# A change to a kernel

A Trainium2 kernel in Tile for eight cores. Each change is traced through the code before it is run; then its result is given, and at the end why.

## The inputs

From the reference program:

~~~python
D_MODEL = 1024
BATCH = 1
SEQ = 1024
DEPTH = 1
D_PLE = 256
D_FF = 2816
MLSTM_HEADS = 4
MLSTM_HEAD_DIM = 128
MLSTM_WIDTH = MLSTM_HEADS * MLSTM_HEAD_DIM
GMLP_HEADS = 4
GMLP_HEAD_DIM = 128
GMLP_WIDTH = GMLP_HEADS * GMLP_HEAD_DIM
MIX_WIDTH = MLSTM_WIDTH + GMLP_WIDTH
CHUNK = 128
CONV_WIDTH = 4
N_NORMS = 8
EPS = 1e-6
IN_COLS = 4 * MLSTM_WIDTH + 2 * MLSTM_HEADS + 2 * GMLP_WIDTH
kernel_name = "hybrid_mlstm_gmlp_macaron_block"
_first_inputs = setup_float32
_narrow_inputs = setup_float32
~~~

The reference program's inputs, by name, type and shape, before any split over the cores:

~~~text
x: bfloat16 [1, 1024, 1024]
p: bfloat16 [1, 1, 1024, 256]
ffn1_gu: bfloat16 [1, 1024, 5632]
ffn1_down: bfloat16 [1, 2816, 1024]
ffn2_gu: bfloat16 [1, 1024, 5632]
ffn2_down: bfloat16 [1, 2816, 1024]
w_in: bfloat16 [1, 1024, 3080]
conv_w: bfloat16 [1, 4, 1024]
conv_b: bfloat16 [1, 1024]
b_if: bfloat16 [1, 8]
mh_norm_g: bfloat16 [1, 512]
gmlp_ln_g: bfloat16 [1, 512]
gmlp_ln_b: bfloat16 [1, 512]
w_spatial: bfloat16 [1, 4, 128, 128]
b_spatial: bfloat16 [1, 4, 128]
w_out: bfloat16 [1, 1024, 1024]
w_ple: bfloat16 [1, 256, 1024]
w_ple_gate: bfloat16 [1, 1024, 1024]
norm_g: bfloat16 [1, 8, 1024]
~~~

## The kernel

This version passes the check below. Parts that the changes do not touch are left out, as marked.

~~~python
import functools
import numpy as np
import ml_dtypes
import concourse.bass as bass
from concourse import mybir
from concourse.kernels.custom_comms.operand import DstId, remote_transfer
from concourse.libnrt import PhysicalAddress, get_dma_mask_from_physical, logical_to_physical_core_id
F32 = mybir.dt.float32
BF = mybir.dt.bfloat16
A = mybir.AluOpType
AF = mybir.ActivationFunctionType
P = 128
EPS = 1e-6
NEG = -1e30
HID = 1408
QK = 128.0 ** -0.5
HALVES = (slice(0, 512), slice(512, 1024))
def input_shard_spec():
    return {"p": (None, None, ("hbm", "core_a", "core_b"), None)}
@functools.cache
def _phys(parity):
    return [logical_to_physical_core_id(c, parity, trn_type="TRN2") for c in range(128)]
def _route(arm, rank):
    me = arm.logical
    ph = _phys(arm.node_id_4 & 1)
    to = ph[me - me % 8 + rank]
    mask = get_dma_mask_from_physical(ph[me], to)
    return DstId(rid=arm.pa.rid, pnc=PhysicalAddress.from_phys(to).pnc), mask
def _tables():
    i = np.arange(P)
    ident = np.eye(P)
    ones = np.ones((P, P))
    upper = (i[:, None] <= i[None, :]).astype(np.float64)
    f32 = np.concatenate([ident, ones, upper], 1).astype(np.float32)
    neg_ts = np.where(i[None, :] > i[:, None], NEG, 0.0)
    bf = np.concatenate([ident, ones, neg_ts], 1).astype(ml_dtypes.bfloat16)
    pair = np.arange(8)[:, None] // 2
    before = np.arange(4)[None, :] < pair
    core = np.concatenate([np.where(before, 0.0, NEG), before * 1.0, (pair == 0) * 1.0, (pair > 0) * 1.0], 1)
    return f32, bf, core.astype(np.float32)
def kernel(tc, ins, outs):
# ... lines 42 to 47 left out
    SYNC = mybir.DependencyInfo(mybir.DependencyClass.Sync, mybir.DependencyReason.DATA)
    with (
        tc.sbuf_pool(name="const", bufs=1) as cp,
        tc.sbuf_pool(name="wts", bufs=1) as wp,
        tc.sbuf_pool(name="act", bufs=1) as ap_,
        tc.sbuf_pool(name="rot", bufs=2) as rp,
        tc.sbuf_pool(name="one", bufs=1) as r1,
        tc.psum_pool(name="ps", bufs=1) as pp,
    ):
        tasks = {}
        V = {}
        E_PE, E_ACT, E_DVE, E_POOL = "pe", "act", "dve", "pool"
        def T(name, eng, dur, deps, fn, alloc=None, free=(), tset=None, net=0.0, at=0.0):
            assert name not in tasks, name
            tasks[name] = dict(name=name, eng=eng, dur=dur, deps=list(deps), fn=fn, alloc=alloc, free=list(free), tset=tset, net=net, at=at, bonus=bonus[0])
        bonus = [0.0]
        BUFS = {"a": 4, "b": 4, "sg_a": 2, "sg_b": 2, "snd_a": 1, "snd_b": 1, "y_a": 1, "y_b": 1, "yg_a": 1, "yg_b": 1}
        def place():
            def hop(a, b):
                return 0.17 if a != b else 0.12 if a == E_DVE else 0.03
            succ = {n: [] for n in tasks}
            for n, t in tasks.items():
# ... lines 70 to 94 left out
            ready = {n for n in tasks if not left[n]}
            index = {n: i for i, n in enumerate(tasks)}
            def earliest(n):
                t = tasks[n]
# ... lines 99 to 142 left out
        def psum(tag, shape, dt=F32):
            return pp.tile(shape, dt, name="bank", tag=f"bank_{tag}", bufs=BUFS[tag])
        def rot(tag, shape, dt, name):
            return (rp if name in ("sg", "dg") else r1).tile(shape, dt, name=name, tag=f"{name}_{tag}")
        recv1 = [ap_.tile([P, 1024], BF, name=f"recv1_{t}") for t in range(2)]
        recv3 = [ap_.tile([P, 1024], BF, name=f"recv3_{t}") for t in range(2)]
        recv5 = ap_.tile([P, 1024], BF, name="recv5")
        halo_in = [ap_.tile([P, 8, 8, 3], BF, name=f"halo_in{t}") for t in range(2)]
        stat_in = [ap_.tile([P, 8, 6], F32, name=f"stat_in{t}") for t in range(2)]
        st_in = [ap_.tile([P, 8, 2, 129], BF, name=f"st_in{t}") for t in range(2)]
        shared = [*recv1, *recv3, recv5, *halo_in, *stat_in, *st_in]
        j_sp = nc.sync.partition_id()
        j_dv = nc.vector.partition_id()
        j_pe = nc.tensor.partition_id()
        j_pl = nc.gpsimd.partition_id()
        jj = j_sp % 2
        seen = cp.tile([P, 16], BF, name="seen")
        nc.vector.memset(seen[:], 0.0)
        seen2 = cp.tile([P, 2], BF, name="seen2")
# ... lines 162 to 164 left out
        rows = cp.tile([P, P], BF, name="rows")
        nc.vector.memset(rows[:], 0.0)
        nc.scalar.dma_start(out=rows[0:64, :], in_=ins["norm_g"][0].rearrange("n (k c) -> (n k) c", c=P))
        cbf = cp.tile([P, 3 * P], BF, name="cbf")
# ... lines 169 to 174 left out
        def load(dst, src, us, limit=0):
            ins_ = nc.sync.dma_start(out=dst, in_=src)
            if limit and len(loads) >= limit:
                tc.add_manual_dep(ins_.ins, loads[-limit].ins.name, SYNC, reason="few loads in flight")
            loads.append(ins_)
            clock[0] += us
            return clock[0] + 0.8
        CH = [(c * 256, 256 if c < 5 else 128) for c in range(6)]
        def load_gu(gu, c, limit=0):
            gv = gu[0].rearrange("(k p) n -> p k n", p=P)
            o, w = CH[c]
            wt = wp.tile([P, 8, 2, w], BF, name=f"gu{c}")
            for s in range(2):
                for ks in (slice(0, 4), slice(4, 8)) if limit else (slice(0, 8),):
                    at = load(wt[:, ks, s, :], gv[:, ks, bass.ds(jj * HID + (s * 2816 + o), w)], 0.95 if limit else 1.6, limit)
            return wt, at
        def load_dn(down, c, limit=0):
            kk = 2 if c < 5 else 1
            wt = wp.tile([P, kk, 1024], BF, name=f"dn{c}")
            dv = down[0, bass.ds(jj * HID + c * 256, kk * P), :].rearrange("(k p) n -> p k n", p=P)
            for k in [slice(i, i + 1) for i in range(kk)] if limit else [slice(0, kk)]:
                at = load(wt[:, k, :], dv[:, k, :], 0.95 if limit else 0.8 * kk, limit)
            return wt, at
        x_sb = [ap_.tile([P, 1024], BF, name=f"x{t}") for t in range(2)]
        def load_x(t):
            return load(x_sb[t][:], ins["x"][0, bass.ds((j_sp // 2) * P + t * 512, P), :], 0.8)
        x_at = [load_x(0)]
        w1 = [load_gu(ins["ffn1_gu"], 0)]
        x_at.append(load_x(1))
        w1.append(load_gu(ins["ffn1_gu"], 1))
        cf = cp.tile([P, 3 * P], F32, name="cf")
        identf, onesf, upperf = (cf[:, i * P:(i + 1) * P] for i in range(3))
        corem = cp.tile([P, 10], F32, name="corem")
        bif = cp.tile([P, 2, 2], BF, name="bif")
        lnb_bc = cp.tile([P, 256], BF, name="lnb_bc")
        bsp = cp.tile([1, 2, P], BF, name="bsp")
        cbr = cp.tile([1, 2, 256], BF, name="cbr")
        wsp = cp.tile([P, 2, P], BF, name="wsp")
        p_sb = cp.tile([P, 256], BF, name="p_sb")
        gbc = {n: cp.tile([P, 1024], BF, name=f"gbc{n}", tag=f"gbc{n % 4}") for n in (1, 3, 5, 7)}
# ... lines 215 to 224 left out
        load(bif[:], ins["b_if"].rearrange("o (g h) -> o g h", g=2)[:, :, bass.ds(jj * 2, 2)].partition_broadcast(P), 0.05)
        load(corem[:], t_core[bass.ds(j_sp, 1), :].partition_broadcast(P), 0.05)
        w1.append(load_gu(ins["ffn1_gu"], 3))
        cf_at = load(cf[:], t_f32[:, :], 0.6)
# ... lines 229 to 235 left out
        w_if = wp.tile([P, 8, 2, 2], BF, name="w_if")
        for s in range(2):
            wif_at = load(w_if[:, :, s, :], wi[:, :, bass.ds(jj * 2 + (2048 + 4 * s), 2)], 0.5, 3)
        w_qk = wp.tile([P, 8, 512], BF, name="wa")
        w_ou = wp.tile([P, 8, 512], BF, name="wb")
        w_vv = wp.tile([P, 8, 512], BF, name="wc")
# ... lines 242 to 247 left out
        w_o = wp.tile([P, 4, 1024], BF, name="w_o")
# ... lines 249 to 256 left out
        w_pl = wp.tile([P, 2, 1024], BF, name="w_pl", tag="wc")
# ... lines 258 to 260 left out
        for h in range(2):
            wt = wp.tile([P, 8, 512], BF, name=("wa", "wb")[h])
            wpg_at.append(load(wt[:], gview[:, :, h * 512:(h + 1) * 512], 3.5, 2))
            w_pg.append(wt)
        neghalf = cp.tile([P, 4], F32, name="neghalf")
        nc.vector.memset(neghalf[:], -0.5)
        euler = cp.tile([P, 16], F32, name="euler")
        nc.vector.memset(euler[:], float(np.e))
        one4 = cp.tile([P, 4], F32, name="one4")
        nc.vector.memset(one4[:], 1.0)
        vt = [ap_.tile([P, 2, 130], BF, name=f"vt{t}") for t in range(2)]
# ... lines 272 to 275 left out
        cols_g = cp.tile([P, 64], F32, name="cols_g")
        nc.vector.tensor_copy(cols_g[:], gT_ps[:])
        def rsqrt_into(r, s):
            nc.gpsimd.tensor_tensor(r, s, neghalf[:, 0:r.shape[-1]], A.pow)
        def exp_small(r, s, n):
            nc.gpsimd.tensor_tensor(r, euler[:, 0:n], s, A.pow)
        def gcol(n):
            return cols_g[:, n * 8:(n + 1) * 8]
# ... lines 284 to 288 left out
        hT1, hT2 = (ap_.tile([P, 11, 2 * P], BF, name=f"hT{i}", tag="hT") for i in (1, 2))
        aT, xnT, fT = ([ap_.tile([P, 8, 3 + P], BF, name=f"{n}{t}", tag=f"T{t}") for t in range(2)] for n in ("aT", "xnT", "fT"))
        eT = ap_.tile([P, 8, 3 + P], BF, name="eT", tag="T0")
        h1 = [ap_.tile([P, 1024], BF, name=f"h1_{t}") for t in range(2)]
        h2 = ap_.tile([P, 2, 1024], BF, name="h2")
        h3 = ap_.tile([P, 1024], BF, name="h3", tag="x0")
        pw = ap_.tile([P, 1024], BF, name="pw", tag="x1")
        cols = cp.tile([P, 20], F32, name="cols")
        cdiag = cp.tile([P, 4, 4, P], BF, name="cdiag")
        mhg, lng = cols[:, 16:18], cols[:, 18:20]
        wsT = cp.tile([P, 2, P], BF, name="wsT")
        Bc = cp.tile([P, 2, P], F32, name="Bc")
        pT = cp.tile([P, 2, P], BF, name="pT")
        fin_sb = ap_.tile([P, 1024], BF, name="fin", tag="h1_0")
        with tc.collective(replica_groups=[list(range(8))], shared_outs=[s[:] for s in shared], sems=28) as cc:
            sems, sent, engines = list(cc.sems), [], set()
            def pair_send(dst, src):
                sem, gone = sems.pop(0), sems.pop()
                sent.append((gone, src))
                for arm in tc.SwitchCoreId([mybir.EngineType.Pool], n=256):
                    to, mask = _route(arm, arm.logical % 8 ^ 1)
                    cc.remote_dma_fused([remote_transfer(dst_ids=[to], dma_engine_mask=mask, remote_sem=sem.sem, src=src, dst=dst)], local_sem=gone)
                    engines.add(mask.bit_count())
                cc.wait_inc(sem, 16, acquire=[dst])
            def sends_done():
                (n,) = engines
                while sent:
                    gone, src = sent.pop(0)
                    cc.wait_inc(gone, n, acquire_for_writing=[src], block_collective=True)
            def broadcast(dst, src, dims):
                sem = sems.pop(0)
                inc = cc.remote_dma_broadcast_einops(dst, src, remote_sem=sem, repeat=f"R p {dims} -> S p R {dims}")
                cc.wait_inc(sem, inc, acquire=[dst])
            def t_rms(pre, tag, src, deps, gain=1.0):
                def square(h):
                    if h == 0:
                        V[pre, "ss"] = rot(tag, [P, 2], F32, "ss_" + pre)
                    junk = rot(tag, [P, 512], BF, "junk")
                    nc.scalar.activation(junk[:], src()[:, HALVES[h]], AF.Square, scale=1 / (32 * gain), accum_out=V[pre, "ss"][:, h:h + 1])
                def total():
                    V[pre, "r"] = r = rot(tag, [P, 2], F32, "r_" + pre)
                    nc.vector.tensor_scalar(r[:, 0:1], V[pre, "ss"][:, 0:1], V[pre, "ss"][:, 1:2], EPS / gain ** 2, A.add, A.add)
                def power():
                    rsqrt_into(V[pre, "r"][:, 1:2], V[pre, "r"][:, 0:1])
                T(pre + "sq0", E_ACT, 0.62, deps[0], lambda: square(0))
                T(pre + "sq1", E_ACT, 0.62, [*deps[1], pre + "sq0"], lambda: square(1))
                T(pre + "sum", E_DVE, 0.13, [pre + "sq0", pre + "sq1"], total)
                T(pre + "pow", E_POOL, 0.52, [pre + "sum"], power)
            def t_normT(pre, tag, src, deps, g, dst):
                t_rms(pre, tag, src, deps)
                def diag():
                    V[pre, "dg"] = rot(tag, [P, P], BF, "dg")
                    nc.vector.tensor_scalar(V[pre, "dg"][:], ident, V[pre, "r"][:, 1:2], None, A.mult)
                def trans(q):
                    V[pre, "ps", q] = ps = psum(tag, [P, 4, P])
                    for k in range(4):
                        kk = q * 4 + k
                        nc.tensor.matmul(ps[:, k, :], lhsT=src()[:, kk * P:(kk + 1) * P], rhs=V[pre, "dg"][:], start=True, stop=True)
                def evac(q):
                    gs = gcol(g)[:, q * 4:(q + 1) * 4].unsqueeze(2).broadcast_to([P, 4, P])
                    nc.vector.tensor_tensor(dst[:, q * 4:(q + 1) * 4, :], V[pre, "ps", q][:], gs, A.mult)
                T(pre + "dg", E_DVE, 0.16, [pre + "pow"], diag)
                for q in range(2):
# ... lines 352 to 354 left out
            def t_post(pre, tag, y, ydeps, g, resid, h_out, y_from, gain):
                t_rms(pre, tag, y, ydeps, gain)
                def gain_(h):
                    if h == 0:
                        V[pre, "yg"] = rot(tag, [P, 1024], BF, "yg")
                    nc.vector.tensor_tensor(V[pre, "yg"][:, HALVES[h]], y()[:, HALVES[h]], gbc[g][:, HALVES[h]], A.mult)
                def add(h):
                    sl = HALVES[h]
                    nc.vector.scalar_tensor_tensor(h_out[:, sl], V[pre, "yg"][:, sl], V[pre, "r"][:, 1:2], resid(sl), A.mult, A.add)
                for h in range(2):
                    T(pre + f"yg{h}", E_DVE, 0.335, [*ydeps[h], *([pre + "yg0"] if h else [])], lambda h=h: gain_(h), alloc=None if h else f"yg_{tag}")
                for h in range(2):
                    T(pre + f"ad{h}", E_DVE, 0.66, [pre + "pow", pre + f"yg{h}"], lambda h=h: add(h), free=[y_from, pre + "yg0"])
                return [[pre + "ad0"], [pre + "ad1"]]
            def t_rows(name, tag, lhs, rhs, nk, h, deps, ats, pieces):
                k0 = 0
                for i, n in enumerate(pieces):
                    def mm(i=i, k0=k0, n=n):
                        if i == 0:
                            V[name] = psum(tag, [P, 512])
                        for k in range(k0, k0 + n):
                            nc.tensor.matmul(V[name][:], lhsT=lhs(k), rhs=rhs(k, h), start=(k == 0), stop=(k == nk - 1))
                    T(name + str(i), E_PE, 0.263 * n, [*deps, *([name + str(i - 1)] if i else [])], mm, alloc=tag if i == 0 else None, at=ats[k0 + n - 1])
                    k0 += n
                return name + str(len(pieces) - 1)
            def t_reduce(pre, tag, lhs, rhs, nk, deps, ats, pieces, recv):
                for h in range(2):
                    last = t_rows(pre + f"mm{h}_", tag, lhs, rhs, nk, h, deps, ats, pieces)
                    sl = HALVES[h]
                    def copy(h=h, sl=sl):
                        if h == 0:
                            V[pre, "snd"] = rot(tag, [P, 1024], BF, "snd")
                        nc.scalar.activation(V[pre, "snd"][:, sl], V[pre + f"mm{h}_"][:], AF.Copy)
                    def send(sl=sl):
                        pair_send(recv[:, sl], V[pre, "snd"][:, sl])
                    def add(h=h, sl=sl):
                        if h == 0:
                            V[pre, "y"] = rot(tag, [P, 1024], BF, "y")
                        nc.vector.tensor_tensor(V[pre, "y"][:, sl], V[pre + f"mm{h}_"][:], recv[:, sl], A.add)
                    T(pre + f"cp{h}", E_ACT, 0.48, [last, *([pre + "cp0"] if h else [])], copy, alloc=None if h else f"snd_{tag}")
                    T(pre + f"sd{h}", E_POOL, 1.0, [pre + f"cp{h}", *([pre + "sd0"] if h else [])], send, net=0.2)
                    T(pre + f"y{h}", E_DVE, 0.6, [pre + f"sd{h}", *([pre + "y0"] if h else [])], add, alloc=None if h else f"y_{tag}", free=[pre + f"mm{h}_0"])
                T(pre + "wt", E_POOL, 0.1, [pre + "y1"], sends_done, free=[pre + "cp0"])
                return lambda: V[pre, "y"], [[pre + "y0"], [pre + "y1"]]
            def t_gu(pre, tag, xT, xdeps, ws, dst):
                out = []
                for u in range(6):
                    n = 2 if u < 5 else 1
                    wt, at = ws[u]
                    name = f"{pre}gu{u}_"
                    parts = [(s, mi) for s in range(2) for mi in range(n)]
                    for i, (s, mi) in enumerate(parts):
                        def mm(i=i, s=s, mi=mi, n=n, wt=wt, name=name):
                            if i == 0:
                                V[name] = psum(tag, [P, 2, n, P])
                            for k in range(8):
                                nc.tensor.matmul(V[name][:, s, mi, :], lhsT=wt[:, k, s, mi * P:(mi + 1) * P], rhs=xT[:, k, 3:3 + P], start=(k == 0), stop=(k == 7))
                        T(name + str(i), E_PE, 0.53, [*xdeps, *([name + str(i - 1)] if i else [])], mm, alloc=tag if i == 0 else None, at=at)
                    def sig(n=n, name=name):
                        V[name, "s"] = sg = rot(tag, [P, 2, P], F32, "sg")
                        nc.scalar.activation(sg[:, 0:n, :], V[name][:, 0], AF.Sigmoid)
                    def mul(n=n, name=name):
                        sg = V[name, "s"]
                        nc.vector.tensor_tensor(sg[:, 0:n, :], sg[:, 0:n, :], V[name][:, 0], A.mult)
                    def mul2(n=n, name=name, u=u):
                        nc.vector.tensor_tensor(dst(2 * u, n), V[name, "s"][:, 0:n, :], V[name][:, 1], A.mult)
                    T(name + "sg", E_ACT, 0.05 + 0.11 * n, [name + str(n - 1)], sig, tset="sig", alloc=f"sg_{tag}")
                    T(name + "m", E_DVE, 0.07 + 0.135 * n, [name + "sg"], mul)
# ... lines 423 to 425 left out
            def c_rows():
                V["rT"] = psum("b", [P, 20], BF)
                nc.tensor.transpose(V["rT"][:], rows[64:84, :], ident[64:84, 64:84])
            T("c_rows", E_PE, 0.07, [], c_rows, alloc="b", at=rows_at)
            T("c_cols", E_DVE, 0.09, ["c_rows"], lambda: nc.vector.tensor_copy(cols[:], V["rT"][:]), free=["c_rows"])
            def c_diag(m):
                for tap in range(4):
                    c = m * 4 + tap
                    nc.gpsimd.tensor_scalar(cdiag[:, m, tap, :], ident, cols[:, c:c + 1], None, A.mult)
            for m in range(4):
                T(f"cdiag{m}", E_POOL, 2.3, ["c_cols"], lambda m=m: c_diag(m))
            def c_ws():
                V["wsT"] = psum("b", [P, 2, P], BF)
                for g in range(2):
                    nc.tensor.transpose(V["wsT"][:, g, :], wsp[:, g, :], ident)
            T("c_ws", E_PE, 0.14, [], c_ws, alloc="b", at=lnb_at)
            T("c_wsT", E_DVE, 0.335, ["c_ws"], lambda: nc.vector.tensor_tensor(wsT[:], V["wsT"][:], upperf.unsqueeze(1).broadcast_to([P, 2, P]), A.mult), free=["c_ws"])
            def c_bc():
                V["Bc"] = psum("b", [P, 2, P])
                for g in range(2):
                    nc.tensor.matmul(V["Bc"][:, g, :], lhsT=lnb_bc[:, g * P:(g + 1) * P], rhs=wsT[:, g, :], start=True, stop=False)
                    nc.tensor.matmul(V["Bc"][:, g, :], lhsT=ones_bf[0:1, :], rhs=bsp[:, g, :], start=False, stop=True)
            T("c_bc", E_PE, 0.5, ["c_wsT"], c_bc, alloc="b")
            T("c_Bc", E_DVE, 0.33, ["c_bc"], lambda: nc.vector.tensor_copy(Bc[:], V["Bc"][:]), free=["c_bc"])
            def dn_rhs(ds):
                return lambda k, h: ds[k // 2][0][:, k % 2, HALVES[h]]
            d1_at = [d1[k // 2][1] for k in range(11)]
            d2_at = [d2[k // 2][1] for k in range(11)]
# ... lines 454 to 456 left out
            for t, tag in ((0, "a"), (1, "b")):
# ... lines 458 to 460 left out
                y, yd = t_reduce(f"r1{tag}", tag, lambda k, t=t: hT1[:, k, t * P:(t + 1) * P], dn_rhs(d1), 11, hd, d1_at, (4, 4, 3), recv1[t])
                ad = t_post(f"p1{tag}", tag, y, yd, 1, lambda sl, t=t: x_res[t][:, sl], h1[t], f"r1{tag}y0", 0.5)
                a_deps.append(t_normT(f"n2{tag}", tag, lambda t=t: h1[t], ad, 2, aT[t][:, :, 3:3 + P]))
            def mixer(t, tag):
                bonus[0] = 12.0 * (t == 0)
                ev = a_deps[t]
                N = lambda n: f"m{tag}{n}"
                a = aT[t][:, :, 3:3 + P]
                tl = {}
                def tile_(shape, name, dt=F32):
                    if name not in tl:
                        tl[name] = ap_.tile(shape, dt, name=f"{name}{t}")
                    return tl[name]
                def D(name, eng, dur, deps, fn, **kw):
                    T(N(name), eng, dur, [d[1:] if d[0] == "!" else N(d) if N(d) in tasks else d for d in deps], fn, **kw)
                def fr(*names):
                    return [N(n) for n in names]
# ... lines 478 to 480 left out
                def f_psg():
                    V[tag, "psg"] = psum(tag, [P, 4])
                    for k in range(8):
                        nc.tensor.matmul(V[tag, "psg"][:], lhsT=a[:, k, :], rhs=w_if[:, k].rearrange("p a b -> p (a b)"), start=(k == 0), stop=(k == 7))
# ... lines 485 to 490 left out
                def f_G():
                    V[tag, "psG"] = ps = psum(tag, [P, 2, P])
                    for h in range(2):
                        nc.tensor.matmul(ps[:, h, :], lhsT=nlf[:, h:h + 1].broadcast_to([P, P]), rhs=upperf, start=(h == 0), stop=False, skip_group_check=True)
                        nc.tensor.matmul(ps[:, h, :], lhsT=li[:, h:h + 1].broadcast_to([P, P]), rhs=identf, start=False, stop=(h == 1), skip_group_check=True)
                D("G", E_PE, 1.07, ["sp"], f_G, alloc=tag)
                def f_psb():
                    V[tag, "psb"] = ps = psum(tag, [P, 3, 2])
                    nc.tensor.matmul(ps[:, 0, :], lhsT=onesf, rhs=nlf[:], start=True, stop=True)
                    nc.tensor.matmul(ps[:, 1, :], lhsT=upperf, rhs=nlf[:], start=True, stop=True)
                    nc.tensor.matmul(ps[:, 2, :], lhsT=upperf, rhs=nlf[:], start=True, stop=False)
                    nc.tensor.matmul(ps[:, 2, :], lhsT=identf, rhs=li, start=False, stop=True)
# ... lines 503 to 506 left out
                def f_nbs():
                    nc.vector.tensor_copy(stat[:, 2:4], V[tag, "psb"][:, 0, :])
                    nc.vector.tensor_copy(stat[:, 6:10], V[tag, "psb"][:, 1:3, :].rearrange("p a b -> p (a b)"))
                D("nbs", E_DVE, 0.14, ["psb"], f_nbs, free=fr("psb"))
                D("U", E_DVE, 0.33, ["G"], lambda: nc.vector.tensor_reduce(stat[:, 0:2], V[tag, "psG"][:], mybir.AxisListType.X, A.max))
                D("kwd", E_DVE, 0.07, ["nbs", "U"], lambda: nc.vector.tensor_tensor(kw_[:], gg, stat[:, 0:2], A.subtract))
                D("kwx", E_POOL, 0.67, ["kwd"], lambda: exp_small(kw_[:], kw_[:], 2))
                def f_G2():
                    for h in range(2):
                        nc.tensor.matmul(V[tag, "psG"][:, h, :], lhsT=ident, rhs=neg_ts, start=False, stop=True, skip_group_check=True)
                D("G2", E_PE, 0.14, ["U"], f_G2)
                ET = tile_([P, 2, P], "ET")
                Ml = tile_([P, 4], "Ml")
                def f_Ml():
                    nc.vector.tensor_reduce(Ml[:, 0:2], V[tag, "psG"][:], mybir.AxisListType.X, A.max)
                    nc.vector.tensor_scalar(Ml[:, 2:4], Ml[:, 0:2], -1.0, None, A.mult)
                D("Ml", E_DVE, 0.53, ["G2"], f_Ml)
                def f_ET():
                    for h in range(2):
                        nc.scalar.activation(ET[:, h, :], V[tag, "psG"][:, h, :], AF.Exp, bias=Ml[:, 2 + h:3 + h])
                D("ET", E_ACT, 0.5, ["Ml"], f_ET, tset="exp", free=fr("G"))
                def f_v(i):
                    if i == 0:
                        V[tag, "psv"] = psum(tag, [P, 512])
                    for k in range(4 * i, 4 * i + 4):
                        nc.tensor.matmul(V[tag, "psv"][:], lhsT=a[:, k, :], rhs=w_vv[:, k, :], start=(k == 0), stop=(k == 7))
# ... lines 533 to 538 left out
                def f_bn():
                    bst = tile_([P, 6], "bst")
                    nc.vector.bn_stats(bst[:], vgf[:])
                    nc.vector.bn_aggr(stat[:, 4:6], bst[:])
                D("bn", E_DVE, 0.54, ["vg"], f_bn)
                D("sbc", E_POOL, 0.3, ["bn", "nbs", "U"], lambda: broadcast(stat_in[t][:], stat[:, 0:6], "f"), net=0.75)
                def f_hs():
                    if t == 0:
                        nc.vector.tensor_scalar(aT[0][:, :, 0:3], halo_in[0][:, bass.ds(prev, 1)].squeeze(1), corem[:, 9:10], None, A.mult)
                    else:
                        hsel = tile_([P, 8, 3], "hsel", BF)
                        nc.vector.tensor_scalar(hsel[:], halo_in[0][:, bass.ds(prev, 1)].squeeze(1), corem[:, 8:9], None, A.mult)
                        nc.vector.scalar_tensor_tensor(aT[1][:, :, 0:3], halo_in[1][:, bass.ds(prev, 1)].squeeze(1), corem[:, 9:10], hsel[:], A.mult, A.add)
                D("hs", E_DVE, 0.14 if t == 0 else 0.42, ["hbc", *(["!mahbc"] if t else [])], f_hs)
                raw = tile_([P, 4, 3 + P], "raw", BF)
                qkT = tile_([P, 4, P], "qkT", BF)
                for s, nm in ((1, "k"), (0, "q")):
                    for m in range(2):
                        def f_mm(s=s, m=m, nm=nm):
                            if m == 0:
                                V[tag, "ps" + nm] = psum(tag, [P, 2, 3 + P])
                            for k in range(8):
                                nc.tensor.matmul(V[tag, "ps" + nm][:, m, :], lhsT=w_qk[:, k, ((1 - s) * 2 + m) * P:((1 - s) * 2 + m + 1) * P], rhs=aT[t][:, k, :], start=(k == 0), stop=(k == 7))
                        D(f"{nm}{m}", E_PE, 0.54, ["hs"] if m == 0 else [f"{nm}0"], f_mm, alloc=tag if m == 0 else None, at=win_at[2 if s else 3])
                    if nm == "k":
                        D("kr", E_DVE, 0.338, ["k1"], lambda: nc.vector.tensor_copy(raw[:, 2:4, :], V[tag, "psk"][:]), free=fr("k0"))
                    else:
                        D("qr", E_ACT, 0.3, ["q1"], lambda: nc.scalar.activation(raw[:, 0:2, :], V[tag, "psq"][:], AF.Copy), free=fr("q0"))
                    def f_conv(s=s, nm=nm):
                        V[tag, "pc" + nm] = psc = psum(tag, [P, 2, P])
                        for m in range(2):
                            for tap in range(4):
                                nc.tensor.matmul(psc[:, m, :], lhsT=cdiag[:, s * 2 + m, tap, :], rhs=raw[:, s * 2 + m, tap:tap + P], start=(tap == 0), stop=False)
                            nc.tensor.matmul(psc[:, m, :], lhsT=cbr[:, s, m * P:(m + 1) * P], rhs=ones_bf[0:1, :], start=False, stop=True)
                    D(nm + "c", E_PE, 0.99, [nm + "r", "cdiag0", "cdiag1", "cdiag2", "cdiag3"], f_conv, alloc=tag)
                    def f_sig(nm=nm):
                        V[tag, "s" + nm] = rot(tag, [P, 2, P], F32, "sg")
                        nc.scalar.activation(V[tag, "s" + nm][:], V[tag, "pc" + nm][:], AF.Sigmoid)
                    D(nm + "s", E_ACT, 0.27, [nm + "c"], f_sig, tset="sig", alloc=f"sg_{tag}")
                    D(nm + "m", E_DVE, 0.335, [nm + "s"], lambda s=s, nm=nm: nc.vector.tensor_tensor(qkT[:, s * 2:s * 2 + 2, :], V[tag, "s" + nm][:], V[tag, "pc" + nm][:], A.mult), free=fr(nm + "c", nm + "s"))
                def f_kt():
                    V[tag, "pskt"] = psum(tag, [P, 2, P], BF)
                    for h in range(2):
                        nc.tensor.transpose(V[tag, "pskt"][:, h, :], qkT[:, 2 + h, :], ident)
                D("kt", E_PE, 0.14, ["km"], f_kt, alloc=tag)
                ke = tile_([P, 2, P], "ke", BF)
                def f_ke():
                    for h in range(2):
                        nc.vector.tensor_scalar(ke[:, h, :], V[tag, "pskt"][:, h, :], kw_[:, h:h + 1], QK, A.mult, A.mult)
                D("ke", E_DVE, 0.39, ["kt", "kwx"], f_ke, free=fr("kt"))
                def f_sa():
                    V[tag, "psa"] = psum(tag, [P, 2, 129])
                    for h in range(2):
                        nc.tensor.matmul(V[tag, "psa"][:, h, :], lhsT=ke[:, h, :], rhs=vt[t][:, h, 0:129], start=True, stop=True)
# ... lines 593 to 596 left out
                def f_S():
                    V[tag, "psS"] = psum(tag, [P, 2, P])
                    for h in range(2):
                        nc.tensor.matmul(V[tag, "psS"][:, h, :], lhsT=qkT[:, h, :], rhs=qkT[:, 2 + h, :], start=True, stop=True)
# ... lines 601 to 603 left out
                def f_Pt():
                    V[tag, "psP"] = psum(tag, [P, 2, P], BF)
                    for h in range(2):
                        nc.tensor.transpose(V[tag, "psP"][:, h, :], Pts[:, h, :], ident)
                D("Pt", E_PE, 0.14, ["Pts"], f_Pt, alloc=tag)
                PT = tile_([P, 2, P], "PT", BF)
                D("PT", E_ACT, 0.27, ["Pt"], lambda: nc.scalar.activation(PT[:], V[tag, "psP"][:], AF.Copy), free=fr("Pt"))
                def f_I():
                    V[tag, "psI"] = psum(tag, [P, 2, 129])
                    for h in range(2):
                        nc.tensor.matmul(V[tag, "psI"][:, h, :], lhsT=PT[:, h, :], rhs=vt[t][:, h, 0:129], start=True, stop=True)
# ... lines 615 to 620 left out
                UA = tile_([P, 2], "UA")
# ... lines 622 to 625 left out
                def f_w():
                    sv = stat_in[t][:].rearrange("p (q w) f -> p w f q", w=2)
                    nc.vector.tensor_copy(st[:], sv[:, bass.ds(par, 1), 0:4, :].squeeze(1))
                    if t == 0:
                        nc.vector.memset(cum[:, :, 0:1], 0.0)
                    else:
                        nc.vector.tensor_copy(cum[:, :, 0:1], V["cum"][:, :, 4:5])
                    for h in range(2):
                        nc.vector.tensor_tensor_scan(cum[:, h, 1:5], one4[:], st[:, 2 + h, :], 0.0 if t == 0 else V["cum"][:, h, 4:5], A.mult, A.add)
                    nc.vector.tensor_tensor(uu[:], st[:, 0:2, :], cum[:, :, 0:4], A.add)
                    nc.vector.tensor_tensor(wq, uu[:], negm, A.add)
                    nc.vector.tensor_reduce(mx[:, 0, :], wq, mybir.AxisListType.X, A.max)
                    if t == 0:
                        nc.vector.tensor_scalar(mx[:, 0, :], mx[:, 0, :], 0.0, None, A.max)
                        nc.vector.tensor_reduce(UA[:], uu[:], mybir.AxisListType.X, A.max)
                    nc.vector.tensor_tensor(wq, wq, mx[:, 0, :].unsqueeze(2).broadcast_to([P, 2, 4]), A.subtract)
                    if t == 0:
                        nc.vector.tensor_scalar(UA[:], UA[:], 0.0, None, A.max)
                        nc.vector.tensor_tensor(wA, uu[:], UA[:].unsqueeze(2).broadcast_to([P, 2, 4]), A.subtract)
                        V.update(cum=cum, UA=UA)
                D("w", E_DVE, 1.65 - 0.35 * t, ["sbc", *(["!maw"] if t else [])], f_w)
                def f_w2():
                    own = cum[:, :, bass.ds(pair, 1)].squeeze(2)
                    nc.vector.tensor_tensor(alpha, mx[:, 0, :], own, A.subtract)
                    if t == 1:
                        nc.vector.tensor_tensor(alpha0, V["UA"][:], own, A.subtract)
                    nc.vector.tensor_tensor(mx[:, 1, :], alpha, Ml[:, 0:2], A.max)
                    if t == 1:
                        nc.vector.tensor_tensor(mx[:, 1, :], mx[:, 1, :], alpha0, A.max)
                    nc.vector.tensor_tensor(alpha, alpha, mx[:, 1, :], A.subtract)
                    nc.vector.tensor_tensor(beta, Ml[:, 0:2], mx[:, 1, :], A.subtract)
                    nc.vector.tensor_tensor(em, nb_, mx[:, 1, :], A.subtract)
                    if t == 1:
                        nc.vector.tensor_tensor(alpha0, alpha0, mx[:, 1, :], A.subtract)
                D("w2", E_DVE, 0.7 + 0.3 * t, ["w", "Ml"], f_w2)
                def f_ex():
                    if t == 0:
                        nc.scalar.activation(ex[:, 0:22], ex[:, 0:22], AF.Exp)
                    else:
                        nc.scalar.activation(wq, wq, AF.Exp)
                        nc.scalar.activation(ex[:, 16:24], ex[:, 16:24], AF.Exp)
                D("ex", E_ACT, 0.11 + 0.25 * t, ["w2"], f_ex, tset="exp")
                tmpI = tile_([P, 2, 129], "tmpI")
                def f_tmpI():
                    for h in range(2):
                        nc.scalar.activation(tmpI[:, h, :], V[tag, "psI"][:, h, :], AF.Copy, scale=beta[:, h:h + 1])
                D("tmpI", E_ACT, 0.5, ["I", "ex"], f_tmpI, free=fr("I"))
                gO = tile_([P, 2, P], "gO", BF)
                gU = tile_([P, 2, P], "gU", BF)
                for i, nm in enumerate("ou"):
                    for m in range(2):
                        def f_ou(i=i, m=m, nm=nm):
                            if m == 0:
                                V[tag, "ps" + nm] = psum(tag, [P, 2, P])
                            for k in range(8):
                                nc.tensor.matmul(V[tag, "ps" + nm][:, m, :], lhsT=w_ou[:, k, (2 * i + m) * P:(2 * i + m + 1) * P], rhs=a[:, k, :], start=(k == 0), stop=(k == 7))
                        D(f"{nm}{m}", E_PE, 0.53, ev if m == 0 else [nm + "0"], f_ou, alloc=tag if m == 0 else None, at=win_at[4 + i])
                D("os", E_ACT, 0.27, ["o1"], lambda: nc.scalar.activation(gO[:], V[tag, "pso"][:], AF.Sigmoid), tset="sig", free=fr("o0"))
                D("ue", E_ACT, 0.27, ["u1"], lambda: nc.scalar.activation(gU[:], V[tag, "psu"][:], AF.Erf, scale=0.5 ** 0.5), tset="sig")
                D("um", E_DVE, 0.335, ["ue"], lambda: nc.vector.scalar_tensor_tensor(gU[:], gU[:], 1.0, V[tag, "psu"][:], A.add, A.mult), free=fr("u0"))
                ln = tile_([P, 4], "ln")
                def f_ln():
                    lp = stat_in[t][:].rearrange("p (q w) f -> p q w f", w=2)[:, bass.ds(pair, 1), bass.ds(1 - par, 1), 4:6].squeeze(1).squeeze(1)
                    nc.vector.tensor_tensor(ln[:, 0:2], stat[:, 4:6], lp, A.add)
                    nc.vector.tensor_scalar(ln[:, 0:2], ln[:, 0:2], 0.5, None, A.mult)
                    nc.vector.tensor_tensor(ln[:, 2:3], stat[:, 4:5], lp[:, 0:1], A.subtract)
                    nc.vector.tensor_tensor(ln[:, 2:3], ln[:, 2:3], ln[:, 2:3], A.mult)
                    nc.vector.tensor_scalar(ln[:, 2:3], ln[:, 2:3], 0.25, 4 * EPS, A.mult, A.add)
                    nc.vector.tensor_tensor(ln[:, 1:2], ln[:, 1:2], ln[:, 2:3], A.add)
                D("ln", E_DVE, 0.93, ["sbc"], f_ln)
                D("lnr", E_POOL, 0.52, ["ln"], lambda: rsqrt_into(ln[:, 3:4], ln[:, 1:2]))
                zt = tile_([P, 256], "zt", BF)
                D("zt", E_DVE, 0.32, ["lnr"], lambda: nc.vector.tensor_scalar(zt[:], vgf[:], ln[:, 0:1], ln[:, 3:4], A.subtract, A.mult))
                mixT = tile_([P, 4, P], "mixT", BF)
                tz = tile_([P, 2, P], "tz")
                def f_z():
                    V[tag, "psz"] = psum(tag, [P, 2, P])
                    for h in range(2):
                        nc.tensor.matmul(V[tag, "psz"][:, h, :], lhsT=zt[:, h * P:(h + 1) * P], rhs=wsT[:, h, :], start=True, stop=True)
                D("z", E_PE, 0.14, ["zt", "c_wsT"], f_z, alloc=tag)
                def f_tz():
                    for h in range(2):
                        nc.vector.scalar_tensor_tensor(tz[:, h, :], V[tag, "psz"][:, h, :], lng[:, h:h + 1], Bc[:, h, :], A.mult, A.add)
                D("tz", E_DVE, 0.53, ["z", "c_Bc"], f_tz, free=fr("z"))
                D("mx2", E_DVE, 0.335, ["tz", "um"], lambda: nc.vector.scalar_tensor_tensor(mixT[:, 2:4, :], tz[:], 0.5, gU[:], A.mult, A.mult))
                sb = st_in[t][:].rearrange("p (q w) h f -> p q w h f", w=2)
                num = tile_([P, 2, 129], "num")
                nums = tile_([P, 2, P], "nums", BF)
                dn = tile_([P, 8], "dn")
                cw = tile_([P, 2, 3, 129], "cw", BF)
                def f_cw(h, q, eng):
                    src, w = sb[:, q, bass.ds(par, 1), h, :].squeeze(1), wq[:, h, q:q + 1]
                    nc.vector.tensor_scalar(cw[:, h, q, :], src, w, None, A.mult)
                for h in range(2):
                    for q in range(3):
                        D(f"cw{h}{q}", E_DVE, 0.165, ["stb", "ex"], lambda h=h, q=q: f_cw(h, q, "dve"))
                if t == 1:
                    def f_XA():
                        V[tag, "psXA"] = psum(tag, [P, 2, 129])
                        for h in range(2):
                            for q in range(4):
                                nc.tensor.matmul(V[tag, "psXA"][:, h, :], lhsT=qkT[:, h, :], rhs=V["cA"][:, h, q, :], start=(q == 0), stop=(q == 3))
                    D("XA", E_PE, 0.8, ["qm", "I"] + [f"!macA{h}{q}" for h in range(2) for q in range(4)], f_XA, alloc=tag)
                    for h in range(2):
                        D(f"nuA{h}", E_DVE, 0.26, ["XA", "tmpI"], lambda h=h: nc.vector.scalar_tensor_tensor(tmpI[:, h, :], V[tag, "psXA"][:, h, :], alpha0[:, h:h + 1], tmpI[:, h, :], A.mult, A.add), free=fr("XA"))
                def f_X(h):
                    if h == 0:
                        V[tag, "psX"] = psum(tag, [P, 2, 129])
                    for q in range(3):
                        nc.tensor.matmul(V[tag, "psX"][:, h, :], lhsT=qkT[:, h, :], rhs=cw[:, h, q, :], start=(q == 0), stop=(q == 2))
                for h in range(2):
                    D(f"X{h}", E_PE, 0.32, [f"cw{h}{q}" for q in range(3)] + ["qm", "I", *(["X0"] if h else [])], lambda h=h: f_X(h), alloc=tag if h == 0 else None)
                for h in range(2):
                    D(f"num{h}", E_DVE, 0.26, [f"X{h}", "tmpI"] if t == 0 else [f"X{h}", f"nuA{h}"], lambda h=h: nc.vector.scalar_tensor_tensor(num[:, h, :], V[tag, "psX"][:, h, :], alpha[:, h:h + 1], tmpI[:, h, :], A.mult, A.add), free=fr("X0"))
                    D(f"nsq{h}", E_ACT, 0.29, [f"num{h}"], lambda h=h: nc.scalar.activation(nums[:, h, :], num[:, h, 0:128], AF.Square, accum_out=dn[:, 6 + h:7 + h]))
                d_ = dn[:, 0:2]
                def f_dn():
                    nc.vector.scalar_tensor_tensor(d_, num[:, :, 128], -1.0, num[:, :, 128], A.mult, A.max)
                    nc.vector.tensor_tensor(d_, d_, em, A.max)
                    nc.vector.tensor_tensor(d_, d_, d_, A.mult)
                    nc.vector.tensor_scalar(d_, d_, EPS, None, A.mult)
                D("dn", E_DVE, 0.66, ["num0", "num1"], f_dn)
                D("dn2", E_DVE, 0.07, ["dn", "nsq0", "nsq1"], lambda: nc.vector.scalar_tensor_tensor(dn[:, 2:4], dn[:, 6:8], 1.0 / P, d_, A.mult, A.add))
                D("hr", E_POOL, 0.67, ["dn2"], lambda: rsqrt_into(dn[:, 4:6], dn[:, 2:4]))
                nb = tile_([P, 2, P], "nb", BF)
                def f_nb():
                    for h in range(2):
                        nc.vector.tensor_scalar(nb[:, h, :], num[:, h, 0:128], dn[:, 4 + h:5 + h], None, A.mult)
                D("nb", E_DVE, 0.39, ["hr"], f_nb)
                def f_H():
                    V[tag, "psH"] = psum(tag, [P, 2, P])
                    for h in range(2):
                        nc.tensor.matmul(V[tag, "psH"][:, h, :], lhsT=nb[:, h, :], rhs=ident, start=True, stop=True)
                D("H", E_PE, 0.14, ["nb"], f_H, alloc=tag)
                def f_mx():
                    for h in range(2):
                        nc.vector.scalar_tensor_tensor(mixT[:, h, :], V[tag, "psH"][:, h, :], mhg[:, h:h + 1], gO[:, h, :], A.mult, A.mult)
                D("mx0", E_DVE, 0.53, ["H", "os"], f_mx, free=fr("H"))
                if t == 0:
                    bonus[0] = -8.0
                    cA = V["cA"] = tile_([P, 2, 4, 129], "cA", BF)
                    def f_cA(h, q):
                        nc.gpsimd.tensor_scalar(cA[:, h, q, :], sb[:, q, bass.ds(par_pl, 1), h, :].squeeze(1), wA[:, h, q:q + 1], None, A.mult)
                    for h in range(2):
                        for q in range(4):
                            D(f"cA{h}{q}", E_POOL, 0.58, ["ex", "stb"], lambda h=h, q=q: f_cA(h, q))
                    bonus[0] = 12.0
                y, yd = t_reduce(N("o_"), tag, lambda k: mixT[:, k, :], lambda k, h: w_o[:, k, HALVES[h]], 4, [N("mx0"), N("mx2")], [wo_at] * 4, (4,), recv3[t])
                ad = t_post(N("P_"), tag, y, yd, 3, lambda sl: h1[t][:, sl], h2[:, t], N("o_y0"), 1.0)
                return t_normT(N("N_"), tag, lambda: h2[:, t], ad, 4, fT[t][:, :, 3:3 + P])
            f_deps = [mixer(0, "a"), mixer(1, "b")]
            bonus[0] = 0.0
            h_deps = []
            for t, tag in ((0, "a"), (1, "b")):
                h_deps += t_gu(f"f2{tag}", tag, fT[t], f_deps[t], w2, lambda m0, n, t=t: hT2[:, m0:m0 + n, t * P:(t + 1) * P])
            def c_pT():
                V["pT"] = psum("b", [P, 2, P], BF)
                for k in range(2):
                    nc.tensor.transpose(V["pT"][:, k, :], p_sb[:, k * P:(k + 1) * P], ident)
            T("c_p", E_PE, 0.14, ["f2agu3_0"], c_pT, alloc="b", at=p_at)
            T("c_pT", E_DVE, 0.2, ["c_p"], lambda: nc.vector.tensor_copy(pT[:], V["pT"][:]), free=["c_p"])
            for h, sl in enumerate(HALVES):
                last = t_rows(f"pw{h}_", "b", lambda k: pT[:, k, :], lambda k, h: w_pl[:, k, HALVES[h]], 2, h, ["c_pT", "mbv1", "n2bev1"], [wpl_at] * 2, (2,))
                T(f"pwc{h}", E_DVE, 0.6, [last], lambda h=h, sl=sl: nc.vector.tensor_copy(pw[:, sl], V[f"pw{h}_"][:]), free=[f"pw{h}_0"])
            jt = j_pe % 2
            off_o, off_m = (1 - jt) * P, jt * P
            for h, sl in enumerate(HALVES):
                last = t_rows(f"dno{h}_", "a", lambda k: hT2[:, k, bass.ds(off_o, P)], dn_rhs(d2), 11, h, h_deps, d2_at, (11,))
                def copy(h=h, sl=sl):
                    if h == 0:
                        V["snd5"] = rot("a", [P, 1024], BF, "snd")
                    nc.scalar.activation(V["snd5"][:, sl], V[f"dno{h}_"][:], AF.Copy)
                T(f"dnoc{h}", E_ACT, 0.48, [last, *(["dnoc0"] if h else [])], copy, alloc=None if h else "snd_a", free=[f"dno{h}_0"])
                T(f"dnos{h}", E_POOL, 1.0, [f"dnoc{h}"], lambda sl=sl: pair_send(recv5[:, sl], V["snd5"][:, sl]), net=0.2)
            for h, sl in enumerate(HALVES):
                last = t_rows(f"dnm{h}_", "a", lambda k: hT2[:, k, bass.ds(off_m, P)], dn_rhs(d2), 11, h, [*h_deps, "dno1_0"], d2_at, (11,))
                def add(h=h, sl=sl):
                    if h == 0:
                        V["y5"] = rot("a", [P, 1024], BF, "y")
                    nc.vector.tensor_tensor(V["y5"][:, sl], V[f"dnm{h}_"][:], recv5[:, sl], A.add)
                T(f"y5{h}", E_DVE, 0.6, [last, f"dnos{h}", *(["y50"] if h else [])], add, alloc=None if h else "y_a", free=[f"dnm{h}_0"])
            T("dnowt", E_POOL, 0.1, ["y51"], sends_done, free=["dnoc0"])
            ad = t_post("p5", "a", lambda: V["y5"], [["y50"], ["y51"]], 5, lambda sl: h2[:, bass.ds(par, 1), sl].squeeze(1), h3, "y50", 0.5)
            ev = t_normT("n6", "a", lambda: h3, ad, 6, eT[:, :, 3:3 + P])
            for h, sl in enumerate(HALVES):
                last = t_rows(f"pg{h}_", "a", lambda k: eT[:, k, 3:3 + P], lambda k, h: w_pg[h][:, k, :], 8, h, ev, [wpg_at[h]] * 8, (8,))
                def gsig(h=h):
                    V["th", h] = rot("ab"[h], [P, 512], BF, "junk")
                    nc.scalar.activation(V["th", h][:], V[f"pg{h}_"][:], AF.Sigmoid)
                def gmul(h=h, sl=sl):
                    if h == 0:
                        V["y7"] = rot("b", [P, 1024], BF, "y")
                    nc.vector.tensor_tensor(V["y7"][:, sl], V["th", h][:], pw[:, sl], A.mult)
                T(f"pgs{h}", E_ACT, 0.48, [last], gsig, tset="sig", free=[f"pg{h}_0"])
                T(f"y7{h}", E_DVE, 0.335, [f"pgs{h}", f"pwc{h}", *(["y70"] if h else [])], gmul, alloc=None if h else "y_b")
            t_post("p7", "b", lambda: V["y7"], [["y70"], ["y71"]], 7, lambda sl: h3[:, sl], fin_sb, "y70", 1.0)
            order, start = place()
            globals()["_PLACED"] = (order, start, tasks)
            with tc.manual_schedule(engines={mybir.EngineType.PE, mybir.EngineType.Activation, mybir.EngineType.DVE, mybir.EngineType.Pool}):
                for n in order:
                    if "_MARK" in globals():
                        _MARK(nc, n)
                    tasks[n]["fn"]()
                if "_MARK" in globals():
                    _MARK(nc, None)
        every = [wp.tile([P, 8, 512], BF, name=f"every{h}", tag=f"gu{h}") for h in range(2)]
        with tc.collective(replica_groups=[list(range(8))], shared_outs=[e[:] for e in every], sems=2) as cc:
            for h, sl in enumerate(HALVES):
                inc = cc.remote_dma_broadcast_einops(every[h][:], fin_sb[:, sl], remote_sem=cc.sems[h], repeat="R p f -> S p R f")
                cc.wait_inc(cc.sems[h], inc, acquire=[every[h][:]])
        ov = out[0].rearrange("(j k p) f -> p k j f", p=P, j=2)
        for h, sl in enumerate(HALVES):
            for j in range(2):
                nc.sync.dma_start(out=ov[:, :, j, sl], in_=every[h][:].rearrange("p (k j) f -> p k j f", j=2)[:, :, j, :])
~~~

## The check

Each version is built for the chip and then run in the instruction-level simulator with its race detector on. The run must end, and the outputs must be finite and agree with the reference within bounds. A version can fail by a data race, a semaphore race, a deadlock, NaN or inf, wrong values, a read of memory that it has not written, or a refusal by the build. The simulator fills memory that was never written with NaN and refuses most reads of bytes that still belong to an earlier tile. Tile gives a tile its slot at its first write; tiles of one tag take their slots in the order in which the code first writes them, while other ready work may be reordered; a deadlock over slots is found when the kernel is built. The race detector takes semaphore waits and drains, with what follows from them, as order. Queue order serves between TensorE's matmuls and transposes, except in the row-tile case below; on another engine it does not order a compute instruction's write after an earlier compute instruction's read, whatever the distance. It also counts as data races, when nothing orders them, two engines on one PSUM bank and 32-partition quadrant, reads included; two matmuls from different row tiles of one tiling mode into one bank and quadrant; and two Pool instructions in which different Q7 cores both read or both write the same 16 partitions, the cores being counted from each operand's start partition. A wait on an engine's compute instruction covers its earlier compute instructions. Most reads of SBUF or PSUM bytes last written under another tensor's name are refused, padding included.

## Change 1, to the kernel above

~~~diff
--- before.py
+++ after.py
@@ -828,12 +828,21 @@
                     tasks[n]["fn"]()
                 if "_MARK" in globals():
                     _MARK(nc, None)
-        every = [wp.tile([P, 8, 512], BF, name=f"every{h}", tag=f"gu{h}") for h in range(2)]
-        with tc.collective(replica_groups=[list(range(8))], shared_outs=[e[:] for e in every], sems=2) as cc:
+        every = [wp.tile([P, 7, 512], BF, name=f"every{h}", tag=f"gu{h}") for h in range(2)]
+        with tc.collective(replica_groups=[list(range(8))], shared_outs=[e[:] for e in every], sems=4) as cc:
+            cc.wait_entry_barrier(synchronizes=[e[:] for e in every])
             for h, sl in enumerate(HALVES):
-                inc = cc.remote_dma_broadcast_einops(every[h][:], fin_sb[:, sl], remote_sem=cc.sems[h], repeat="R p f -> S p R f")
-                cc.wait_inc(cc.sems[h], inc, acquire=[every[h][:]])
-        ov = out[0].rearrange("(j k p) f -> p k j f", p=P, j=2)
+                for arm in tc.SwitchCoreId([mybir.EngineType.Pool], n=256):
+                    me = arm.logical % 8
+                    if me == 0:
+                        ph = _phys(arm.node_id_4 & 1)[arm.logical:arm.logical + 8]
+                        n = sum(get_dma_mask_from_physical(other, ph[0]).bit_count() for other in ph[1:])
+                        cc.wait_inc(cc.sems[h], n, acquire=[every[h][:]])
+                    else:
+                        to, mask = _route(arm, 0)
+                        dst = every[h][:, me // 2 + 4 * (me % 2) - 1, :]
+                        cc.remote_dma_fused([remote_transfer(dst_ids=[to], dma_engine_mask=mask, remote_sem=cc.sems[h].sem, src=fin_sb[:, sl], dst=dst)])
+        ov = out[0].rearrange("(c p) f -> p c f", p=P)
         for h, sl in enumerate(HALVES):
-            for j in range(2):
-                nc.sync.dma_start(out=ov[:, :, j, sl], in_=every[h][:].rearrange("p (k j) f -> p k j f", j=2)[:, :, j, :])
+            nc.sync.dma_start(out=ov[:, 0, sl], in_=fin_sb[:, sl])
+            nc.sync.dma_start(out=ov[:, 1:8, sl], in_=every[h][:])
~~~

### Trace

1. The diff, hunk by hunk.
 - `every` shrinks from `[P, 8, 512]` to `[P, 7, 512]`, still two bf16 tiles in pool `wts`, tags `gu0` and `gu1`.
 - The collective takes `sems=4` instead of 2; only `cc.sems[0]` and `cc.sems[1]` are named.
 - `cc.wait_entry_barrier(synchronizes=[...])` is added over both tiles.
 - The broadcast and its wait on every core are removed. In their place is a Pool switch: the arm with `me == 0` waits, and the other arms send one `[P, 512]` slice to rank 0.
 - `ov` becomes `(c p) f -> p c f`. Four output DMAs on `nc.sync` become two per half: chunk 0 from `fin_sb`, chunks 1 to 7 from `every[h]`.

2. Space. The first `gu0` tile is `[P, 8, 2, 256]` bf16, 4096 elements or 8192 bytes per partition. The new `every` is 7 * 512 = 3584 elements, 7168 bytes. A tag's slot takes its largest tile, so the slot does not grow.

3. Do the chunks land in the right rows? In the old code rank R filled `every[:, R, :]`, read as `(k j)` with j fastest, so R = 2k + j, and it went to row chunk 4j + k. The new slot is `me // 2 + 4 * (me % 2) - 1`. For me = 1: 0 + 4 - 1 = 3, output chunk 4; the old one was j = 1, k = 0, chunk 4. For me = 2: 1 + 0 - 1 = 0, chunk 1; the old one was chunk 1. For me = 4: slot 1, chunk 2. For me = 7: 3 + 4 - 1 = 6, chunk 7; the old one was chunk 7. Ranks 3, 5 and 6 give slots 4, 5 and 2. All seven slots 0 to 6 are distinct, and rank 0's own chunk is 0, taken from `fin_sb`. On core 0 the layout is right.

4. Shapes and operands of the output DMAs. `ov[:, 1:8, sl]` is `[P, 7, 512]` and matches `every[h][:]`; `ov[:, 0, sl]` is `[P, 512]` and matches `fin_sb[:, sl]`. Both sources are bf16 in SBUF, and the old code already stored a bf16 tile to `out` from this queue, so no new cast appears. Partition stays in dim 0. Nothing illegal shows here.

5. Is `fin_sb` final when it is sent? It was written by the `p7ad0` and `p7ad1` steps on VectorE, inside the earlier context, under the name `fin`. The send names `src=fin_sb[:, sl]` and the store names it as input, so each has a read dependency on those writes. The new send gives no `local_sem`, whereas `pair_send` did. `sends_done` waited there because the send buffer was to be rewritten; `fin_sb` has no later writer in the printed lines, so no rewrite is left unguarded.

6. May a remote write into core 0 land before core 0 has stopped reading its old `gu0` or `gu1` weights? The entry barrier over `every` stands before all sends. Its internals are not printed, but its argument names exactly the destination tiles, so this suspicion finds no support in the visible lines.

7. The wait count. In `pair_send` the receiver waits 16 for one sender, while the local count is `mask.bit_count()`. Here the receiver waits the sum of seven `bit_count()` values. If the pair mask has 16 bits, both forms agree and each sender contributes its own engine count. If a remote increment were always 16, the right total would be 112, and smaller masks would let the wait pass early. The mask function is not printed, nor is the increment rule of `remote_dma_fused`, so the passing 16 cannot be reconciled with certainty. For the visible call, the same routine `get_dma_mask_from_physical(other, ph[0])` has the same arguments as each sender's `_route(arm, 0)`: own physical id, then that of rank 0. For me = 0, `arm.logical` is the base, so `ph[1:]` are ranks 1 to 7. The terms therefore match the senders' masks one by one. The point stays open as a lesser risk.

8. Two halves use two different semaphores, so half 1 cannot fill half 0's count. Only the full sum of seven senders is waited for. Within one half, no other increments on the same semaphore are printed.

9. Who writes `every` on cores 1 to 7? The removed line `cc.remote_dma_broadcast_einops(every[h][:], fin_sb[:, sl], ...)` delivered all eight ranks' rows to each core, and the removed `cc.wait_inc(cc.sems[h], inc, acquire=[every[h][:]])` made each core wait for them. Now take core 3. Its arm is the `else` branch: `to, mask = _route(arm, 0)`, so the destination is rank 0's memory, slot 1 + 4 - 1 = 4. Nothing is sent to core 3 by any arm, because every sender has rank 0 as target. Core 0 sends nothing. So no byte of core 3's `every[0]` or `every[1]` is written under that name.

10. Is the read guarded by the core? The final loop stands outside the switch and the collective: `nc.sync.dma_start(out=ov[:, 1:8, sl], in_=every[h][:])`. It has no condition on `arm` or `partition_id()`, so core 3 executes it for h = 0 and h = 1. On core 3 it reads 7168 bytes per partition of the `gu0` slot, and those bytes were last written by a load of the FFN weights, for instance `gu0` from `load_gu(ins["ffn1_gu"], 0)` (a later user of the tag for `w2` lies in left-out lines). They are another tensor's bytes, which the check refuses to read.

11. Does some other line claim those bytes for `every` on core 3? The barrier synchronises; it carries no data. `shared_outs=[e[:] for e in every]` declares destinations. The `acquire` sits only in the rank 0 arm. For the building of dependencies, that acquire and the named `dst` may count as a first write, which lets the build go through; but in core 3's memory no data arrives. Nothing closes the suspicion.

12. What if the read were tolerated? Cores 1 to 7 would then store old weights into chunks 1 to 7 of their `out`, and chunk 0 would hold their own rank's rows instead of rank 0's. Core 3's `fin_sb` belongs in chunk 5. Those outputs are right only if nobody looks at any core but 0, and that is not printed. That would be a wrong-value fault behind the read fault.

13. Ranking. The read of `every` on the seven other cores is certain on every schedule and precedes any comparison of outputs. The wait count is only a possible fault, depending on unseen masks. The forecast is a refused read of bytes still belonging to the earlier weight tile; the remaining chance of passing rests on the shared-tile declaration being counted as ownership and on only core 0's output being compared.

Verdict before the run: it reads memory that it has not written, or goes out of bounds (chance of passing: 23 in 100).

### Result

The version read memory that it had not written, or went out of bounds.

~~~text
concourse.bass_interp.WorkerFailure: Worker process crashed during simulation: 2 (exit code 1), 3 (exit code 1), 4 (exit code 1), 5 (exit code 1), 6 (exit code 1), 7 (exit code 1), 8 (exit code 1)
Worker 2 raised RuntimeError: Attempt to read data for sbuf tensor every0_4746 (id: 266) accessed memory that's potentially conflicting with
- gu0_226 (line 186, id: 52)
(The other workers' errors are in this exception's `raised`, and on stderr.)
~~~

## Trying a fix

Steps 9 and 10 found it: workers 2 to 8 are cores 1 to 7, and worker 2's `every0_4746` overlaps `gu0_226`, loaded at line 186. Only rank 0 is sent rows, so only rank 0 may run the stores; a switch on the issuing queue supplies that.

~~~diff
--- before.py
+++ after.py
@@ -844,5 +844,7 @@
                         cc.remote_dma_fused([remote_transfer(dst_ids=[to], dma_engine_mask=mask, remote_sem=cc.sems[h].sem, src=fin_sb[:, sl], dst=dst)])
         ov = out[0].rearrange("(c p) f -> p c f", p=P)
-        for h, sl in enumerate(HALVES):
-            nc.sync.dma_start(out=ov[:, 0, sl], in_=fin_sb[:, sl])
-            nc.sync.dma_start(out=ov[:, 1:8, sl], in_=every[h][:])
+        for arm in tc.SwitchCoreId([mybir.EngineType.SP], n=256):
+            if arm.logical % 8 == 0:
+                for h, sl in enumerate(HALVES):
+                    nc.sync.dma_start(out=ov[:, 0, sl], in_=fin_sb[:, sl])
+                    nc.sync.dma_start(out=ov[:, 1:8, sl], in_=every[h][:])
~~~

Cores 1 to 7 no longer read `every`, while rank 0's stores still wait for the announced counts. Three risks remain: the switch may not be accepted on the SP queue, the outputs of the other cores may also be compared and are now unwritten, and the sum of `bit_count()` values may differ from the real increments, since `pair_send` waits for a fixed 16. The count weighs most. Chance of passing: 48 in 100.

The patched version passed the check.

The pass confirms that the seven other cores no longer read `every`, that SP accepts the switch and that the sum of `bit_count()` values serves in the simulator; the patched version was not run on a chip. It cures the fault and keeps the gather. These lines now leave `out` unwritten on those cores. Line 186 is `wt = wp.tile(...)`; the loads follow it. Only the stores from `every` have a dependency on the counts, not those from `fin_sb`.

## Why change 1 failed

The deciding rule, in the check, refuses a read of bytes that still belong to an earlier tile. This `cc.wait_inc` could not guard the other cores: it merely declares a count, and the join pads the other arms, so a later read there is released although no data has come. The passing kernel's broadcast filled `every` on all cores, so its unguarded stores read delivered bytes everywhere.

On a chip (not run) the seven cores would copy stale bytes of their slots into `out`. Whether that harms anything depends on how `out` is held, which is not printed.

The trace in hindsight. Steps 9 and 10 decided it, and both hold on that point. Step 1 is false in "the arm with `me == 0` waits": here, without `block_collective=True`, `cc.wait_inc` only declares a count and holds no engine. Step 9's "made each core wait for them" is too wide in the same way: the line held no engine, and the later reads of `every[h]` waited. The other numbers recount correctly: 8192 and 7168 bytes, slots 0 to 6, core 3 in slot 4 and chunk 5. Step 10's later user of `gu0` rests on left-out lines. Step 7's doubt about the count is settled for the simulator, since the patched version keeps the sum and passes. Step 12's wrong stores are absent from the patched version, where only rank 0 stores.

To carry over. When a broadcast to every core becomes a gather to one, check that each later read of the destination runs only on a core that receives those bytes or has written them itself, because on any other core the slot still holds the earlier tile.
